# A change to a kernel

A Trainium2 kernel in raw Bass for eight cores. Each change is traced through the code before it is run; then its result is given, and at the end why.

## The inputs

From the reference program:

~~~python
D_MODEL = 1024
BATCH = 8
SEQ = 2048
DEPTH = 2
W_POOL = D_MODEL // 2
W_SSM = D_MODEL // 2
W_LRU = D_MODEL // 2
W_GMLP = D_MODEL // 2
N_BRANCH = 4
W_BRANCH = D_MODEL // 2
POOL_WINDOWS = (2, 4, 8, 16)
POOL_GROUPS = 4
POOL_GC = W_POOL // POOL_GROUPS
SSM_H = 16
SSM_G = W_SSM // SSM_H
SSM_P = 64
SSM_DT_MIN = 1e-3
SSM_DT_MAX = 1e-1
LRU_BLOCKS = 8
LRU_BC = W_LRU // LRU_BLOCKS
LRU_C = 8.0
CONV_W = 4
GMLP_CHUNK = 128
GMLP_GROUPS = 4
GMLP_GC = W_GMLP // GMLP_GROUPS
D_FF = 4 * D_MODEL
D_IN = W_POOL + W_SSM + 2 * W_LRU + 2 * W_GMLP
SPLITS = (W_POOL, W_POOL + W_SSM, W_POOL + W_SSM + W_LRU, W_POOL + W_SSM + 2 * W_LRU)
EPS = 1e-6
def setup_inputs(seed: int = 0) -> dict:
    key = jax.random.key(seed)
    it = iter(jax.random.split(key, 48))
    nk = lambda: next(it)
    f32 = jnp.float32
    def nrm(shape, scale):
        return jax.random.normal(nk(), shape, f32) * scale
    def gain(shape):
        return 1.0 + 0.05 * jax.random.normal(nk(), shape, f32)
    Dp = DEPTH
    n_idx = jnp.arange(SSM_P, dtype=f32)
    lam_re = -0.5 + 0.01 * jax.random.normal(nk(), (Dp, 2, SSM_G, SSM_P), f32)
    lam_im = jnp.pi * n_idx + 0.01 * jax.random.normal(nk(), (Dp, 2, SSM_G, SSM_P), f32)
    log_dt = jax.random.uniform(nk(), (Dp, 2, SSM_G), f32, np.log(SSM_DT_MIN), np.log(SSM_DT_MAX))
    a0 = jax.random.uniform(nk(), (Dp, 2, W_LRU), f32, 0.9, 0.999)
    s0 = a0 ** (1.0 / LRU_C)
    lru_lam = jnp.log(s0) - jnp.log1p(-s0)
    return {
        'x': nrm((BATCH, SEQ, D_MODEL), 1.0),
        'c': nrm((BATCH, D_MODEL), 1.0),
        'ada_w': nrm((Dp, D_MODEL, 6 * D_MODEL), 0.5 * D_MODEL ** -0.5),
        'ada_b': nrm((Dp, 6 * D_MODEL), 0.02),
        'norm1_g': gain((Dp, D_MODEL)),
        'w_in': nrm((Dp, D_MODEL, D_IN), D_MODEL ** -0.5),
        'pool_w': nrm((Dp, POOL_GROUPS, POOL_GC, POOL_GC), POOL_GC ** -0.5),
        'pool_scale': gain((Dp, W_POOL)),
        'ssm_lam_re': lam_re,
        'ssm_lam_im': lam_im,
        'ssm_log_dt': log_dt,
        'ssm_b_re': nrm((Dp, SSM_G, SSM_P, SSM_H), (2 * SSM_H) ** -0.5),
        'ssm_b_im': nrm((Dp, SSM_G, SSM_P, SSM_H), (2 * SSM_H) ** -0.5),
        'ssm_c_re': nrm((Dp, 2, SSM_G, SSM_H, SSM_P), (2 * SSM_P) ** -0.5),
        'ssm_c_im': nrm((Dp, 2, SSM_G, SSM_H, SSM_P), (2 * SSM_P) ** -0.5),
        'ssm_d': nrm((Dp, W_SSM), 0.5),
        'ssm_glu_w': nrm((Dp, W_SSM, W_SSM), W_SSM ** -0.5),
        'ssm_glu_b': nrm((Dp, W_SSM), 0.02),
        'lru_conv_w': nrm((Dp, CONV_W, W_LRU), CONV_W ** -0.5),
        'lru_conv_b': nrm((Dp, W_LRU), 0.02),
        'lru_wa': nrm((Dp, 2, LRU_BLOCKS, LRU_BC, LRU_BC), LRU_BC ** -0.5),
        'lru_ba': nrm((Dp, 2, W_LRU), 0.02),
        'lru_wx': nrm((Dp, 2, LRU_BLOCKS, LRU_BC, LRU_BC), LRU_BC ** -0.5),
        'lru_bx': nrm((Dp, 2, W_LRU), 0.02),
        'lru_lam': lru_lam,
        'gmlp_norm_g': gain((Dp, W_GMLP)),
        'gmlp_ws': nrm((Dp, GMLP_GROUPS, GMLP_CHUNK, GMLP_CHUNK), 0.5 * GMLP_CHUNK ** -0.5),
        'gmlp_bs': gain((Dp, GMLP_GROUPS, GMLP_CHUNK)),
        'w_branch': nrm((Dp, N_BRANCH, W_BRANCH, D_MODEL), W_BRANCH ** -0.5),
        'w_gate': nrm((Dp, D_MODEL, N_BRANCH * D_MODEL), D_MODEL ** -0.5),
        'b_gate': nrm((Dp, N_BRANCH * D_MODEL), 0.02),
        'w_out': nrm((Dp, D_MODEL, D_MODEL), D_MODEL ** -0.5),
        'norm2_g': gain((Dp, D_MODEL)),
        'w_ff1': nrm((Dp, D_MODEL, D_FF), D_MODEL ** -0.5),
        'w_ff2': nrm((Dp, D_FF, D_MODEL), D_FF ** -0.5),
        'final_g': gain((D_MODEL,)),
    }
~~~

## The kernel

This version passes the check below. Parts that the changes do not touch are left out, as marked.

~~~python
import itertools
import numpy as np
from contextlib import ExitStack
import concourse.bass as bass
import concourse.mybir as mybir
from concourse.bass_utils import run_bass_kernel_spmd
F32 = mybir.dt.float32
BF16 = mybir.dt.bfloat16
I32 = mybir.dt.int32
AF = mybir.ActivationFunctionType
ALU = mybir.AluOpType
L = 2048
D = 1024
DEPTH = 2
# ... lines 15 to 23 left out
        self.sem = stack.enter_context(nc.semaphore(name))
# ... lines 25 to 29 left out
    def mark(self, *event):
        self.count += self.step
        self.counted[(self.name,) + event] = self.count
        return self.step
# ... lines 34 to 39 left out
    def wait_ge(self, flag, *event):
        value = flag.at(*event)
        if value > self.passed.get(flag.name, 0):
            self.e.wait_ge(flag.sem, value)
            self.passed[flag.name] = value
# ... lines 45 to 51 left out
    def f32(self, cols):
        a = self.ap[:, self.top:self.top + cols]
        self.top += cols
        self.peak = max(self.peak, self.top)
        assert self.top <= self.words, f"arena overflow {self.top} > {self.words}"
        return a
# ... lines 58 to 63 left out
def weights_in(nc):
    dram_in = lambda name, shape: nc.dram_tensor(name, list(shape), F32, kind="ExternalInput").ap()
    x_d = dram_in("x", [L, D])
    cb_d = dram_in("cb", [8, 128])
    pm_d = dram_in("pm", [128, 20 * 128])
    Wd = []
    for l in range(DEPTH):
        Wd.append(dict(
# ... lines 72 to 75 left out
            ssc=dram_in(f"ssc{l}", [128, 3 * 64]),
# ... lines 77 to 94 left out
def plan_sbuf(A):
    B = Bufs()
    B.ident = A.f32(128)
    B.onesb = A.bf16(128)
    B.pcol = [A.f32(PVROWS) for _ in range(DEPTH)]
    B.modt = [A.f32(48) for _ in range(DEPTH)]
    B.modA = [A.f32(16) for _ in range(DEPTH)]
    B.cond = A.f32(8)
    B.epsc = A.f32(1)
    B.halfpi = A.f32(1)
    B.onec = A.f32(1)
    B.magicc = A.f32(1)
    B.signs = A.f32(2)
    B.quarter = A.f32(1)
    B.turnsc = A.f32(2)
    B.ident3 = A.bf16(192)
    h_top = A.top
    B.hT = A.bf16(8 * L).rearrange("p (c t) -> p c t", c=8)
    x_top = A.top
    B.xT = A.f32(8 * L).rearrange("p (c t) -> p c t", c=8)
    top = A.top
    fixed = top + 16384
    def rms_bufs(R):
        R.rt = A.f32(512)
# ... lines 119 to 125 stand in the diff
    B.cbt = A.f32(128)
    B.xtok = [A.f32(D) for _ in range(3)]
    assert A.top <= fixed
    A.top = front
    B.zt = A.bf16(4 * L).rearrange("p (c i k) -> p c i k", c=4, i=8)
    B.s_rms = Bufs()
    rms_bufs(B.s_rms)
    A.top = fixed - 2048
    B.wss = A.bf16(8 * 512).rearrange("p (k n) -> p k n", k=8)
    A.top = fixed
    B.prm = A.f32(1664)
    B.pr, B.pi = [B.prm[:, i * 576:(i + 1) * 576].rearrange("p (n t) -> p n t", n=64) for i in range(2)]
    B.fre, B.fim, B.phi8, B.rho8 = [B.prm[:, 1152 + i * 64:1216 + i * 64] for i in range(4)]
    B.iot = B.prm[:, 1408:1664]
    B.ssb = A.f32(256).rearrange("p (v g h) -> p v g h", v=2, g=8)
    B.scc = A.f32(512).rearrange("p (v d g h) -> p v d g h", v=2, d=2, g=8)
    B.c1b = A.bf16(256).rearrange("p (d g h) -> p d g h", d=2, g=8)
    B.ssd = A.f32(32)
    B.dm = A.f32(128).rearrange("p (g h) -> p g h", g=8)
    B.bb = [A.f32(256).rearrange("p (d g h) -> p d g h", d=2, g=8) for _ in range(2)]
    B.bx = A.bf16(16 * 240).rearrange("p (d g m) -> p d g m", d=2, g=8)
    scr = A.top
    B.tv = [A.f32(1024) for _ in range(2)]
    B.BTo = A.bf16(16 * 192).rearrange("p (n m) -> p n m", n=16)
    B.Cst = [A.bf16(16 * 128).rearrange("p (n m) -> p n m", n=16) for _ in range(2)]
    B.kst = [A.bf16(128).rearrange("p (g h) -> p g h", g=8) for _ in range(2)]
    prep_end = A.top
    B.angs = [B.BTo.rearrange("p n m -> p (n m)")[:, i * 1024:(i + 1) * 1024] for i in range(2)]
    A.top = scr
    B.ssc = A.f32(192).rearrange("p (i n) -> p i n", i=3)
    B.par = [A.f32(64) for _ in range(6)]
    B.pw = [A.f32(576).rearrange("p (n t) -> p n t", n=64) for _ in range(4)]
    B.iot_i = A.f32(256)
    assert A.top <= prep_end
    A.top = prep_end
    A.top = fixed
    B.wgm = A.bf16(8 * 1024).rearrange("p (k n) -> p k n", k=8)
    B.wpo = A.bf16(8 * 512).rearrange("p (k n) -> p k n", k=8)
    B.pmb = A.bf16(20 * 128).rearrange("p (g v t) -> p g v t", g=4, v=5)
    B.pwb = A.bf16(4 * 128).rearrange("p (g d) -> p g d", g=4)
    B.gng = A.f32(512)
    B.gws = A.bf16(4 * 128).rearrange("p (g q) -> p g q", g=4)
    B.gbs = A.bf16(512)
    mix2 = A.top
    A.top = x_top
    B.U = [A.bf16(8 * 256).rearrange("p (g k) -> p g k", g=8) for _ in range(2)]
    B.BT = [A.bf16(16 * 192).rearrange("p (n m) -> p n m", n=16) for _ in range(2)]
    B.Ca = [A.bf16(16 * 128).rearrange("p (n m) -> p n m", n=16) for _ in range(2)]
    B.Cb = [A.bf16(16 * 128).rearrange("p (n m) -> p n m", n=16) for _ in range(2)]
    B.Ml = A.bf16(32 * 128).rearrange("p (g m) -> p g m", g=32)
    B.rho = A.f32(64)
    B.cosT = [A.bf16(1024) for _ in range(2)]
    B.sinT = [A.bf16(1024) for _ in range(2)]
    B.xa = [A.bf16(1024) for _ in range(2)]
    B.xs = [A.bf16(1024) for _ in range(2)]
    B.yast = [A.bf16(512), A.bf16(512)]
    assert A.top <= top, (A.top, top)
    A.top = top
    B.G = [A.bf16(1024).rearrange("p (g k) -> p g k", g=4) for _ in range(2)]
    B.Pp = [[A.bf16(4 * 258).rearrange("p (g k) -> p g k", g=4) for _ in range(2)] for _ in range(2)]
    B.guT = A.bf16(4 * L).rearrange("p (c t) -> p c t", c=4)
    B.gv = A.f32(8 * 512).rearrange("p (n c) -> p n c", n=8)
    B.utok = A.bf16(16 * 512).rearrange("p (n c) -> p n c", n=16)
    B.vn = [A.bf16(512), A.bf16(512)]
    assert A.top <= fixed, (A.top, fixed)
    A.top = mix2
    B.ygt = [A.bf16(1024).rearrange("p (g k) -> p g k", g=4) for _ in range(2)]
    B.pooled = [A.bf16(512) for _ in range(2)]
    B.gsq = A.f32(512)
    B.ssq = A.f32(16)
    B.ydst = [A.bf16(512).rearrange("p (g q) -> p g q", g=4) for _ in range(2)]
    A.top = x_top
    B.ygT = A.bf16(4 * L).rearrange("p (c i k) -> p c i k", c=4, i=8)
    B.wgl = A.bf16(4 * 512).rearrange("p (k n) -> p k n", k=4)
    B.sg = [A.f32(512), A.f32(512)]
    B.ybst = [A.bf16(L) for _ in range(2)]
    B.macc = B.xT
    A.top = top
    B.zrp = A.f32(L + 4)
    B.xc = A.f32(L)
    B.xcb = A.bf16(L)
    B.rr, B.ii, B.a2, B.hsum = [A.f32(L) for _ in range(4)]
    B.ycst = A.bf16(L)
    B.cl, B.cl2, B.lt1, B.lt2 = A.f32(8), A.f32(8), A.f32(8), A.f32(8)
    B.yk = A.bf16(4 * L).rearrange("p (c t) -> p c t", c=4)
    B.sgt = [A.f32(512), A.f32(512)]
    B.mtmp = [A.f32(512), A.f32(512)]
    B.wgb = [A.bf16(8 * 128).rearrange("p (k n) -> p k n", k=8) for _ in range(3)]
    B.wbb = [A.bf16(4 * 128).rearrange("p (k n) -> p k n", k=4) for _ in range(3)]
    B.wlr = [A.bf16(8 * 256).rearrange("p (k n) -> p k n", k=8) for _ in range(2)]
    B.lbd = A.bf16(16 * 128).rearrange("p (i c) -> p i c", i=16)
    A.top = top
    B.mrg = A.bf16(8 * L).rearrange("p (c t) -> p c t", c=8)
    B.xin = [A.f32(L) for _ in range(2)]
    B.wob = [A.bf16(8 * 128).rearrange("p (k n) -> p k n", k=8) for _ in range(2)]
    A.top = h_top
    B.h2 = A.bf16(8 * 1024).rearrange("p (c t) -> p c t", c=8)
    B.w1b = [A.bf16(8 * 512).rearrange("p (k n) -> p k n", k=8) for _ in range(2)]
    A.top = top
    B.w2b = [A.bf16(16 * 128).rearrange("p (k n) -> p k n", k=16) for _ in range(3)]
    B.f1 = A.bf16(16 * 1024).rearrange("p (c t) -> p c t", c=16)
    B.fsq = [A.f32(512), A.f32(512)]
    A.top += 512
    B.f_rms = Bufs()
    rms_bufs(B.f_rms)
    assert A.top == fixed
    A.top = top
    B.osq = A.bf16(8 * 512).rearrange("p (c t) -> p c t", c=8)
    B.ort = A.f32(512)
    B.yn = A.f32(8 * 512).rearrange("p (c t) -> p c t", c=8)
    B.otok = [A.f32(D), A.f32(D)]
    return B
def emit_program(table):
    nc = bass.Bass("TRN2", target_bir_lowering=False)
    x_d, cb_d, pm_d, Wd = weights_in(nc)
# ... lines 241 to 245 left out
    prm_d = nc.dram_tensor("prmscr", [DEPTH, 128, 1664], F32, kind="Internal").ap()
    bt_d = nc.dram_tensor("btscr", [DEPTH, 4, 128, 3072], BF16, kind="Internal").ap()
    c_d = nc.dram_tensor("cscr", [DEPTH, 4, 2, 128, 2048], BF16, kind="Internal").ap()
    k_d = nc.dram_tensor("kscr", [DEPTH, 32, 16, 15, 16], BF16, kind="Internal").ap()
    ang_d = nc.dram_tensor("angscr", [DEPTH, 16, 128, 1024], BF16, kind="Internal").ap()
    counted = {}
    with ExitStack() as st:
        AW = 53000
        arena_t = st.enter_context(nc.sbuf_tensor("arena", [128, AW], F32))
        A = Arena(arena_t[:], AW)
        banks = [st.enter_context(nc.psum_tensor(f"ps{i}", [128, 512], F32))[:] for i in range(8)]
        block = st.enter_context(nc.Block())
        B = plan_sbuf(A)
        flag = lambda name, step=1: Flag(nc, st, name, table, counted, step)
        joined = {e: flag("join_" + e) for e in ("pe", "act", "dve", "pool", "sp")}
# ... lines 261 to 263 left out
        pv_tr = flag("pv_tr")
        pcol_ok = flag("pcol_ok")
# ... lines 266 to 278 stand in the diff
        r_xn = flag("r_xn")
        h_ok = flag("h_ok")
# ... lines 281 to 288 left out
        sc_in = flag("sc_in", 16)
# ... lines 290 to 292 left out
        prm_out = flag("prm_out", 16)
# ... lines 294 to 297 left out
        a_pw = flag("a_pw")
# ... lines 299 to 302 left out
        a_c = flag("a_c")
        a_km = flag("a_km")
        a_k = flag("a_k")
        a_tx = flag("a_tx")
        a_ta = flag("a_ta")
        a_fr = flag("a_fr")
# ... lines 309 to 311 left out
        k_out = flag("k_out", 16)
# ... lines 313 to 360 left out
        def join(P, who, stage):
            P.e.drain().then_inc(joined[who].sem, joined[who].mark(stage))
            for other in joined:
# ... lines 364 to 370 stand in the diff
            if k < 8:
                return [("gu", (k - 4) * 4 + j) for j in range(4)] + [("sv", 2 * (k - 5) + j) for j in range(2) if k > 4]
# ... lines 373 to 380 left out
        def pe_rms(P, l, which, tt, R):
# ... lines 382 to 384 left out
            for c in range(8):
                mm = P.e.matmul(banks[0], lhsT=B.onesb, rhs=R.sq[:, c, :], start=c == 0, stop=c == 7)
# ... lines 387 to 405 stand in the diff
            for i in range(2 * (s - 3), 2 * (s - 2)) if 3 <= s <= 6 else []:
                P.wait_ge(a_bx, l, q)
                if i >= 2:
                    P.wait_ge(a_bt, l, q, i - 2)
                elif q > 0:
                    P.wait_ge(a_k, l, q - 1) if i == 0 else P.wait_ge(a_bt, l, q - 1, 7)
                elif l > 0:
                    P.wait_ge(joined["dve"], ("merge", 0))
                for h in range(2):
                    d, g = (i * 2 + h) // 8, (i * 2 + h) % 8
                    blk0 = 0 if d == 0 else 7
                    mm = pe.matmul(pb[i % 2][:, h * 192:(h + 1) * 192], lhsT=B.bx[:, d, g, blk0 * 16:blk0 * 16 + 128], rhs=B.ident3, start=True, stop=True)
                mm.then_inc(a_btm.sem, a_btm.mark(l, q, i))
            if s == 6:
                P.wait_ge(a_c1, l, q)
                P.wait_ge(a_bt, l, q, 6)
                for g in range(8):
                    pe.matmul(pb[0][:, g * 32:g * 32 + 16], lhsT=B.bx[:, 0, g, 0:128], rhs=B.c1b[:, 0, g, :], start=True, stop=False)
                    pe.matmul(pb[0][:, g * 32:g * 32 + 16], lhsT=B.bx[:, 1, g, 0:128], rhs=B.c1b[:, 1, g, :], start=False, stop=True)
                    mm = pe.matmul(pb[0][0:112, g * 32 + 16:g * 32 + 32], lhsT=B.bx[:, 1, g, 128:240], rhs=B.c1b[:, 1, g, :], start=True, stop=True)
                mm.then_inc(a_km.sem, a_km.mark(l, q))
        def pe_front(P, l):
            pe = P.e
            def zs_tile(tt):
                P.wait_ge(w_in, l, "wss")
                P.wait_ge(h_ok, l, 0, tt)
                for j in range(4):
                    i = tt * 4 + j
                    if i >= 3:
                        P.wait_ge(p_act if i % 2 == 1 else p_dve, l, "zs", i - 3)
# ... lines 436 to 453 stand in the diff
                    pe_state(P, l, k)
                if k >= 3 and k % 2 == 1:
# ... lines 456 to 460 left out
        def pe_fill(P, l, kind, n):
# ... lines 462 to 466 left out
            if kind == "utok":
                P.wait_ge(w_po, l)
                for kc in range(8):
                    mm = pe.matmul(bank, lhsT=B.hT[:, kc, n * 128:(n + 1) * 128], rhs=B.wpo[:, kc, :], start=kc == 0, stop=kc == 7)
            elif kind == "gv":
                P.wait_ge(w_gm, l)
                for kc in range(8):
                    mm = pe.matmul(bank, lhsT=B.hT[:, kc, n * 128:(n + 1) * 128], rhs=B.wgm[:, kc, 512:1024], start=kc == 0, stop=kc == 7)
            elif kind == "gu":
                P.wait_ge(w_gm, l)
                j, tt = n % 4, n // 4
                for kc in range(8):
                    mm = pe.matmul(bank, lhsT=B.wgm[:, kc, j * 128:(j + 1) * 128], rhs=B.hT[:, kc, tt * 512:(tt + 1) * 512], start=kc == 0, stop=kc == 7)
            elif kind == "sv":
# ... lines 481 to 483 left out
                for g in range(4):
                    pe.matmul(bank[:, g * 128:(g + 1) * 128], lhsT=B.vn[n % 2][:, g * 128:(g + 1) * 128], rhs=B.gws[:, g, :], start=True, stop=False)
                    mm = pe.matmul(bank[:, g * 128:(g + 1) * 128], lhsT=B.onesb[0:1, :], rhs=B.gbs[0:1, g * 128:(g + 1) * 128], start=False, stop=True)
            elif kind == "po":
# ... lines 488 to 490 left out
                for n4 in range(4):
                    nt = tt * 4 + n4
                    srcs = [ns for ns in (nt - 1, nt, nt + 1) if 0 <= ns < 16]
                    for i, ns in enumerate(srcs):
                        v = 0 if ns == nt - 1 else 2 if ns == nt + 1 else 3 if nt == 0 else 4 if nt == 15 else 1
                        mm = pe.matmul(bank[:, n4 * 128:(n4 + 1) * 128], lhsT=B.utok[:, ns, g * 128:(g + 1) * 128], rhs=B.pmb[:, g, v, :], start=i == 0, stop=i == len(srcs) - 1)
            else:
# ... lines 498 to 500 left out
                mm = pe.matmul(bank, lhsT=B.pwb[:, g, :], rhs=B.pooled[n % 2], start=True, stop=True)
            mm.then_inc(p_mm.sem, p_mm.mark(l, kind, n))
        def pe_state(P, l, u):
# ... lines 504 to 509 left out
            for v in range(2):
                for g in range(4):
                    g8 = (B4 % 2) * 4 + g
                    mm = pe.matmul(banks[v * 2 + g // 2][:, (g % 2) * 256:(g % 2 + 1) * 256], lhsT=B.BT[q % 2][:, d * 8 + g8, v * 64:v * 64 + 128], rhs=B.U[q % 2][:, g8, :], start=True, stop=True)
                mm.then_inc(s_x.sem, s_x.mark(l, u) if v == 1 else s_x.mark(l, u, "X"))
        def pe_output(P, l, b):
# ... lines 516 to 522 left out
            for g in range(4):
# ... lines 524 to 526 left out
                for d in range(2):
                    pe.matmul(dst, lhsT=B.Ca[q % 2][:, d * 8 + g8], rhs=B.Pp[d][0][:, g, 1:257], start=False, stop=False)
                    mm = pe.matmul(dst, lhsT=B.Cb[q % 2][:, d * 8 + g8], rhs=B.Pp[d][1][:, g, 1:257], start=False, stop=d == 1)
                mm.then_inc(s_y.sem, s_y.mark(l, b) if g == 3 else s_y.mark(l, b, g))
        def pe_glu(P, l):
# ... lines 532 to 534 left out
            for i in range(16):
# ... lines 536 to 538 left out
                for kc in range(4):
                    mm = pe.matmul(banks[6 + i % 2], lhsT=B.wgl[:, kc, ob * 128:(ob + 1) * 128], rhs=B.ygT[:, kc, 2 * ti:2 * ti + 2, :].rearrange("p i k -> p (i k)"), start=kc == 0, stop=kc == 3)
                mm.then_inc(glu_mm.sem, glu_mm.mark(l, i))
        def pe_tile(P, l, t):
# ... lines 543 to 547 left out
            for kc in range(8):
                mm = pe.matmul(banks[4 + t % 2], lhsT=B.wgb[w % 3][:, kc, :], rhs=B.hT[:, kc, tt * 512:(tt + 1) * 512], start=kc == 0, stop=kc == 7)
# ... lines 550 to 553 left out
            for kc in range(4):
                mm = pe.matmul(banks[6 + t % 2], lhsT=B.wbb[w % 3][:, kc, :], rhs=B.yk[:, kc, tt * 512:(tt + 1) * 512], start=kc == 0, stop=kc == 3)
            mm.then_inc(m_mm.sem, m_mm.mark(l, "proj", t))
        def pe_lru_in(P, l, j, part):
            P.wait_ge(w_lr[j % 2], l, j)
            for tt in range(4):
# ... lines 560 to 563 left out
                for kc in range(8):
                    mm = P.e.matmul(banks[tt], lhsT=B.wlr[j % 2][:, kc, part * 128:(part + 1) * 128], rhs=B.hT[:, kc, tt * 512:(tt + 1) * 512], start=kc == 0, stop=kc == 7)
# ... lines 566 to 575 left out
        def pe_merge(P, l):
# ... lines 577 to 595 left out
            for do in range(8):
                P.wait_ge(wo_in[do % 2], l, do)
                for tt in range(4):
# ... lines 599 to 601 left out
                    for kc in range(8):
                        P.wait_ge(m_mrg, l, kc, tt)
                        mm = pe.matmul(banks[i % 4], lhsT=B.wob[do % 2][:, kc, :], rhs=B.mrg[:, kc, tt * 512:(tt + 1) * 512], start=kc == 0, stop=kc == 7)
                    mm.then_inc(m_mm.sem, m_mm.mark(l, "out", i))
        def pe_program(pe):
            P = Prog(pe)
            P.wait_ge(consts, "all")
            for l in range(DEPTH):
                P.wait_ge(pv_in, l)
                pe.transpose(out=banks[l][:, 0:128], in_=B.pvt[l][:, 0, :], identity=B.ident)
                pe.transpose(out=banks[l][:, 128:160], in_=B.pvt[l][0:32, 1, :], identity=B.ident[0:32, 0:32]).then_inc(pv_tr.sem, pv_tr.mark(l))
# ... lines 613 to 634 stand in the diff
                join(P, "pe", ("zs", l))
                pe_mix(P, l)
# ... lines 637 to 643 left out
                for p in range(4):
                    hf = p // 2
                    for fc in range(16):
                        fi = p * 4 + fc // 4
                        P.wait_ge(w1_in[fi % 2], l, fi)
                        for t2 in range(2):
# ... lines 650 to 653 left out
                            for kc in range(8):
                                mm = pe.matmul(banks[2 + g % 3], lhsT=B.w1b[fi % 2][:, kc, fc % 4 * 128:(fc % 4 + 1) * 128], rhs=B.h2[:, kc, t2 * 512:(t2 + 1) * 512], start=kc == 0, stop=kc == 7)
                            mm.then_inc(f_mm.sem, f_mm.mark(l, "f1", g))
                    for do in range(8):
                        di = p * 8 + do
                        P.wait_ge(w2_in[di % 3], l, di)
                        for t2 in range(2):
# ... lines 661 to 663 left out
                            for fc in range(16):
                                P.wait_ge(f_dve, l, "f1", (p * 16 + fc) * 2 + t2)
                                mm = pe.matmul(banks[5 + o % 2], lhsT=B.w2b[di % 3][:, fc, :], rhs=B.f1[:, fc, t2 * 512:(t2 + 1) * 512], start=fc == 0, stop=fc == 15)
                            mm.then_inc(f_mm.sem, f_mm.mark(l, "x", o))
                            if o == 17:
# ... lines 669 to 676 stand in the diff
                for c in range(8):
                    mm = pe.matmul(banks[0], lhsT=B.onesb, rhs=B.osq[:, c, :], start=c == 0, stop=c == 7)
                mm.then_inc(o_pe.sem, o_pe.mark("sum", tt))
                P.wait_ge(o_dve, "yn", tt)
                for n4 in range(4):
                    n = tt * 4 + n4
                    for cg in range(2):
                        bank = banks[2 + (n * 2 + cg) % 4]
                        if n >= 2:
                            P.wait_ge(o_act if cg == 0 else o_dve, "ot", n - 2)
                        for c4 in range(4):
                            tr = pe.transpose(out=bank[:, c4 * 128:(c4 + 1) * 128], in_=B.yn[:, cg * 4 + c4, n4 * 128:(n4 + 1) * 128], identity=B.ident)
                        tr.then_inc(o_pe.sem, o_pe.mark("tr", n, cg))
        def act_rms_sq(P, l, which, tt, R):
            if tt >= 1:
                P.wait_ge(r_sum, l, which, tt - 1)
            P.e.activation(out=R.sq, in_=B.xT[:, :, tt * 512:(tt + 1) * 512], func=AF.Square).then_inc(r_sq.sem, r_sq.mark(l, which, tt))
        def act_rms_rt(P, l, which, tt, R):
# ... lines 695 to 697 left out
            P.e.activation(out=R.rt, in_=banks[0], func=AF.Sqrt, bias=B.epsc[:, 0:1], scale=1.0 / D).then_inc(r_rt.sem, r_rt.mark(l, which, tt))
# ... lines 699 to 726 left out
        def act_params(P, l):
# ... lines 728 to 740 left out
            act.activation(out=la, in_=ta, func=AF.Sin, scale=-TWO_PI).then_inc(a_act.sem, a_act.mark(l, "sn"))
            act.activation(out=B.phi8, in_=ta[:, :, 8], func=AF.Copy, scale=-1.0).then_inc(a_act.sem, a_act.mark(l, "phi8"))
            P.wait_ge(a_act, l, "abs")
            act.activation(out=xx, in_=xx, func=AF.Sin, scale=-TWO_PI, bias=B.halfpi[:, 0:1]).then_inc(a_act.sem, a_act.mark(l, "cs"))
        def act_prep(P, l, q, s):
            act = P.e
            pb = (banks[1], banks[7])
            for i in range(2 * (s - 3), 2 * (s - 2)) if 3 <= s <= 6 else []:
# ... lines 749 to 752 left out
                act.activation(out=B.BTo[:, 2 * i:2 * i + 2, :], in_=pb[i % 2][:, 0:384].rearrange("p (n m) -> p n m", n=2), func=AF.Copy).then_inc(a_bt.sem, a_bt.mark(l, q, i))
            if s >= 9:
                u = 4 * q + s - 9
                P.wait_ge(a_fr, l, u)
                if u % 4 < 2:
                    P.wait_ge(bt_out, l, q)
                else:
                    P.wait_ge(ang_out[u % 2], l, u - 2)
# ... lines 761 to 766 stand in the diff
                act.activation(out=B.tv[1], in_=B.tv[0], func=AF.Identity, bias=B.magicc[:, 0:1]).then_inc(a_ta.sem, a_ta.mark(l, u))
        def act_mix(P, l):
            act = P.e
            def states(u):
                b = u % 2
                for v, dst in ((0, B.xa[b]), (1, B.xs[b])):
# ... lines 773 to 778 left out
                    for h in range(2):
                        ev = act.activation(out=dst[:, h * 512:(h + 1) * 512], in_=banks[v * 2 + h], func=AF.Copy)
# ... lines 781 to 922 left out
        def act_program(act):
# ... lines 924 to 926 left out
            act.activation(out=B.cond, in_=banks[2][:, 0:8], func=AF.Silu).then_inc(cond_ok.sem, cond_ok.mark(0))
            act_params(P, 1)
# ... lines 929 to 937 stand in the diff
            full = lambda tt: slice(tt * 512, (tt + 1) * 512)
            half = lambda tt: slice((tt % 2) * 512, (tt % 2 + 1) * 512)
            for l in range(DEPTH):
# ... lines 941 to 974 left out
            for tt in range(4):
                if tt > 0:
                    P.wait_ge(o_pe, "sum", tt - 1)
                act.activation(out=B.osq, in_=B.xT[:, :, full(tt)], func=AF.Square).then_inc(o_act.sem, o_act.mark("sq", tt))
# ... lines 979 to 981 left out
                act.activation(out=B.ort, in_=banks[0], func=AF.Sqrt, bias=B.epsc[:, 0:1], scale=1.0 / D).then_inc(o_act.sem, o_act.mark("rt", tt))
                for n4 in range(4):
# ... lines 984 to 987 left out
                    act.activation(out=B.otok[n % 2][:, 0:512], in_=banks[2 + (n * 2) % 4], func=AF.Copy).then_inc(o_act.sem, o_act.mark("ot", n))
        def dve_rms(P, l, which, tt, R, mods=()):
# ... lines 990 to 994 left out
            for c in range(8):
# ... lines 996 to 998 left out
                    P.wait_ge(h_ok, l, which, tt - 1)
# ... lines 1000 to 1010 stand in the diff
                for j in (1, 3):
# ... lines 1012 to 1014 left out
            mods = range(24) if l + 1 < DEPTH else []
            for tt in range(4):
                dve_rms(P, l, 0, tt, B.s_rms)
# ... lines 1018 to 1029 stand in the diff
            ins.then_inc(a_dve.sem, a_dve.mark(*event))
            P.wait_ge(a_dve, *event)
        def dve_params(P, l):
            dve = P.e
            dt, lrdt, th, t1, t2, phi = B.par
            la, xx, ta, mg = B.pw
            lr, li = B.ssc[:, 0], B.ssc[:, 1]
            fre, fim = B.fre, B.fim
            step = itertools.count()
            then = lambda ins: dve_then(P, ins, l, "par", next(step))
            tt_ = lambda o, a, b, op: then(dve.tensor_tensor(out=o, in0=a, in1=b, op=op))
            over_t = lambda a: a.unsqueeze(2).to_broadcast([128, 64, 9])
            if l + 1 < DEPTH:
                P.wait_ge(prm_out, l + 1)
            else:
                P.wait_ge(a_pool, "iota")
                then(dve.tensor_copy(out=B.iot, in_=B.iot_i.bitcast(I32)))
            tau = B.iot[:, 0:9].unsqueeze(1).to_broadcast([128, 64, 9])
            P.wait_ge(a_act, l, "dt")
            tt_(lrdt, lr, dt, ALU.mult)
            dve.tensor_tensor(out=la, in0=over_t(lrdt), in1=tau, op=ALU.mult).then_inc(a_dve.sem, a_dve.mark(l, "la"))
            tt_(th, li, dt, ALU.mult)
            then(dve.tensor_scalar(out=t1, in0=th, scalar1=1.0 / TWO_PI, scalar2=MAGIC, op0=ALU.mult, op1=ALU.add))
            then(dve.tensor_scalar(out=t2, in0=th, scalar1=1.0 / TWO_PI, scalar2=None, op0=ALU.mult))
            then(dve.scalar_tensor_tensor(out=phi, in0=t1, scalar=MAGIC, in1=t2, op0=ALU.subtract, op1=ALU.subtract))
            then(dve.tensor_scalar(out=phi, in0=phi, scalar1=-1.0, scalar2=None, op0=ALU.mult))
            tt_(xx, over_t(phi), tau, ALU.mult)
            then(dve.tensor_scalar(out=ta, in0=xx, scalar1=MAGIC, scalar2=None, op0=ALU.add))
            dve.scalar_tensor_tensor(out=ta, in0=ta, scalar=MAGIC, in1=xx, op0=ALU.subtract, op1=ALU.subtract).then_inc(a_dve.sem, a_dve.mark(l, "fr"))
            P.wait_ge(a_act, l, "cs")
            tt_(B.pr, mg, xx, ALU.mult)
            tt_(B.pi, mg, la, ALU.mult)
            tt_(t1, lr, lr, ALU.mult)
            tt_(t2, li, li, ALU.mult)
            tt_(t1, t1, t2, ALU.add)
            then(dve.reciprocal(out=t1, in_=t1))
            then(dve.tensor_scalar(out=th, in0=B.pr[:, :, 1], scalar1=-1.0, scalar2=None, op0=ALU.add))
            tt_(fre, th, lr, ALU.mult)
            tt_(t2, B.pi[:, :, 1], li, ALU.mult)
            tt_(fre, fre, t2, ALU.add)
            tt_(fre, fre, t1, ALU.mult)
            tt_(fim, B.pi[:, :, 1], lr, ALU.mult)
            tt_(t2, th, li, ALU.mult)
            tt_(fim, fim, t2, ALU.subtract)
            dve.tensor_tensor(out=fim, in0=fim, in1=t1, op=ALU.mult).then_inc(a_pw.sem, a_pw.mark(l))
            P.wait_ge(a_pw, l)
        def dve_prep(P, l, q, s):
# ... lines 1077 to 1104 left out
            elif s < 3:
                d = s - 1
                tv = [t.rearrange("p (g j h) -> p g j h", g=8, j=8) for t in B.tv]
# ... lines 1108 to 1118 left out
                bx = dve.tensor_tensor(out=B.bx[:, d, :, blk0 * 16:blk0 * 16 + 128].rearrange("p g (j h) -> p g j h", j=8), in0=tv[0], in1=tv[1], op=ALU.add)
                bx.then_inc(a_bx.sem, a_bx.mark(l, q) if d == 1 else a_bx.mark(l, q, 0))
                P.wait_ge(a_bx, l, q) if d == 1 else P.wait_ge(a_bx, l, q, 0)
            elif s < 7:
                w, d = (s - 3) // 2, (s - 3) % 2
                tv = [t.rearrange("p (g j h) -> p g j h", g=8, j=8) for t in B.tv]
# ... lines 1125 to 1130 left out
                dve.tensor_tensor(out=tv[0], in0=prb, in1=c1 if w == 0 else c2, op=ALU.mult).then_inc(a_dve.sem, a_dve.mark(l, q, s, "m"))
                tt_(tv[1], pib, c2 if w == 0 else c1, ALU.mult)
                dve.tensor_tensor(out=B.Cst[w][:, d * 8:d * 8 + 8].rearrange("p n (i h) -> p n i h", i=8), in0=tv[0], in1=tv[1], op=ALU.add if w == 0 else ALU.subtract).then_inc(a_c.sem, a_c.mark(l, q, w, d))
                P.wait_ge(a_c, l, q, w, d)
            elif s == 7:
                bank = banks[1].rearrange("p (g e h) -> p g e h", g=16, e=2)[:, 0:8]
                P.wait_ge(a_km, l, q)
                if q > 0:
                    P.wait_ge(k_out, l, q - 1, 14)
                dve.tensor_tensor(out=B.kst[0], in0=B.dm, in1=bank[:, :, 0, :], op=ALU.add).then_inc(a_k.sem, a_k.mark(l, q, 0))
                dve.tensor_copy(out=B.kst[1][0:112], in_=bank[0:112, :, 1, :]).then_inc(a_k.sem, a_k.mark(l, q))
            if s >= 9:
# ... lines 1143 to 1156 stand in the diff
                    dve_unit(P, l, k - 1)
                for kind, n in fill_at(k) if k < 16 else []:
# ... lines 1159 to 1212 left out
        def dve_tile(P, l, t):
            dve = P.e
            w, b, tt = t // 4, t % 2, t % 4
            nb, dch = w // 8, w % 8
# ... lines 1217 to 1307 left out
        def mod_scale(P, l, last):
            P.wait_ge(mod_add, l, last)
            pc = B.pcol[l]
            for i, (s, g) in enumerate(((8, R_N1G), (32, R_N2G))):
                P.e.scalar_tensor_tensor(out=B.modA[l][:, i * 8:i * 8 + 8], in0=B.modt[l][:, s:s + 8], scalar=1.0, in1=pc[:, g:g + 8], op0=ALU.add, op1=ALU.mult).then_inc(
                    mod_add.sem, mod_add.mark(l, "A", i))
        def dve_program(dve):
# ... lines 1315 to 1319 left out
            dve.memset(B.quarter[0:64], 0.25)
            dve.memset(B.quarter[64:128], 0.0)
# ... lines 1322 to 1325 left out
            for l in range(DEPTH):
                P.wait_ge(pv_tr, l)
                dve.tensor_copy(out=B.pcol[l], in_=banks[l][:, 0:PVROWS]).then_inc(pcol_ok.sem, pcol_ok.mark(l))
            P.wait_ge(pcol_ok, 1)
            dve.tensor_copy(out=B.ident3[:, 0:128], in_=B.ident).then_inc(pcol_ok.sem, pcol_ok.mark("id3"))
# ... lines 1331 to 1346 stand in the diff
            full = lambda tt: slice(tt * 512, (tt + 1) * 512)
            for l in range(DEPTH):
# ... lines 1349 to 1396 left out
        def lru_weights(P, l, j):
            if j >= 2:
                P.wait_ge(u_mm, l, "zg", j - 2, 3)
            P.e.dma_start(out=B.wlr[j % 2], in_=Wd[l]["wlr"][j].rearrange("p (k n) -> p k n", k=8)).then_inc(w_lr[j % 2].sem, w_lr[j % 2].mark(l, j))
        def merge_weights(P, l, w):
# ... lines 1402 to 1404 left out
            P.e.dma_start(out=B.wgb[b], in_=Wd[l]["wgate"][k, dch].rearrange("p (k n) -> p k n", k=8)).then_inc(wg_in[b].sem, wg_in[b].mark(l, w, "g"))
            P.e.dma_start(out=B.wbb[b], in_=Wd[l]["wbr"][k, dch].rearrange("p (k n) -> p k n", k=4)).then_inc(wg_in[b].sem, wg_in[b].mark(l, w))
        def pool_program(pool):
# ... lines 1408 to 1412 left out
            pool.memset(B.onec, 1.0)
            pool.memset(B.magicc, MAGIC)
            P.wait_ge(consts, "ones")
            pool.affine_select(out=B.ident, in_=B.ident, pattern=[[-1, 128]], compare_op=ALU.is_equal, fill=0.0, base=0, channel_multiplier=1).then_inc(consts.sem, consts.mark("id"))
            pool.drain().then_inc(consts.sem, consts.mark("all"))
# ... lines 1418 to 1423 stand in the diff
                W = Wd[l]
                if l == 0:
# ... lines 1426 to 1429 left out
                    P.wait_ge(prm_out, 0)
# ... lines 1431 to 1433 left out
                    P.wait_ge(k_out, 0, 3, 14)
# ... lines 1435 to 1497 left out
        def mod_weights(P, l, n):
            nb = 5 if l == 0 else 3
            if n >= nb:
                P.wait_ge(mod_mm, l, n - nb)
            P.e.dma_start(out=B.awq[n % nb], in_=Wd[l]["adaw"][:, n * 256:(n + 1) * 256].rearrange("(kc p) n -> p kc n", p=128)).then_inc(aq_in[n % nb].sem, aq_in[n % nb].mark(l, n))
        def sp_prep_in(P, l, q):
            if q > 0:
                P.wait_ge(a_c, l, q - 1, 1, 1)
            P.e.dma_start(out=B.ssb, in_=Wd[l]["ssb"].rearrange("p (v g h) -> p v g h", v=2, g=32)[:, :, q * 8:q * 8 + 8, :]).then_inc(sb_in.sem, sb_in.mark(l, q))
            P.e.dma_start(out=B.scc, in_=Wd[l]["sscc"].rearrange("p (v d n h) -> p v d n h", v=2, d=2, n=32)[:, :, :, q * 8:q * 8 + 8, :]).then_inc(sC_in.sem, sC_in.mark(l, q))
        def sp_prep(P, l, q, s):
            if s in (4, 6):
                w = s // 2 - 2
                P.wait_ge(a_c, l, q, w, 1)
                P.e.dma_start(out=c_d[l, q, w], in_=B.Cst[w].rearrange("p n m -> p (n m)")).then_inc(c_out[w].sem, c_out[w].mark(l, q))
            if s == 6:
                if q < 3:
# ... lines 1515 to 1528 stand in the diff
            P.wait_ge(c_out[1], l, 3)
            P.wait_ge(k_out, l, 3, 14)
# ... lines 1531 to 1543 left out
        def sp_y(P, l, nb):
            for tt in range(4):
                if nb > 0:
                    P.wait_ge(m_mm, l, "proj", (nb * 8 - 1) * 4 + tt)
                P.e.dma_start(out=B.yk[:, :, tt * 512:(tt + 1) * 512], in_=y_d[BRANCHES[nb], :, :, tt * 512:(tt + 1) * 512]).then_inc(y_in[tt].sem, y_in[tt].mark(l, nb))
        def sp_program(sp):
            P = Prog(sp)
            for l in range(DEPTH):
                sp.dma_start(out=B.pvt[l][:, 0, :], in_=Wd[l]["pv"][0:128, :]).then_inc(pv_in.sem, pv_in.mark(l, "lo"))
                sp.dma_start(out=B.pvt[l][0:32, 1, :], in_=Wd[l]["pv"][128:160, :]).then_inc(pv_in.sem, pv_in.mark(l))
                P.wait_ge(pv_in, l)
            sp.dma_start(out=B.cbt[0:8, :], in_=cb_d).then_inc(cb_in.sem, cb_in.mark(0))
# ... lines 1556 to 1574 stand in the diff
                W = Wd[l]
                for c in range(8):
                    sp.dma_start(out=xs_d[c], in_=B.xT[:, c, :]).then_inc(xs_out.sem, xs_out.mark(l, c))
                for n in range(24) if l == 0 else []:
                    for s in steps_at(24 + n):
                        sp_prep(P, 0, s // 13, s % 13)
                for j in range(4):
                    P.wait_ge(p_act if j % 2 == 0 else p_dve, l, "zs", 12 + j)
                    sp.dma_start(out=zs_d[j * 8:(j + 1) * 8].rearrange("g h i k -> (g h) (i k)"), in_=B.zt[:, j].rearrange("p i k -> p (i k)")).then_inc(zs_out.sem, zs_out.mark(l, j))
# ... lines 1584 to 1587 left out
                join(P, "sp", ("zs", l))
                sp_units(P, l, 0)
                sp_angles(P, l, 0)
                sp.dma_start(out=B.rho, in_=prm_d[l, :, 1344:1408]).then_inc(rho_in.sem, rho_in.mark(l))
                sp_angles(P, l, 1)
                for j in range(8):
                    sp.dma_start(out=B.Ml[j * 16:(j + 1) * 16].rearrange("h g (i x) -> h g i x", i=8), in_=k_d[l, :, :, 7 - j:15 - j, :].rearrange("g h i x -> h g i x")).then_inc(ml_in.sem, ml_in.mark(l, j))
# ... lines 1595 to 1758 left out
~~~

## The check

Each version is built for the chip and then run in the instruction-level simulator with its race detector on. The run must end, and the outputs must be finite and agree with the reference within bounds. A version can fail by a data race, a semaphore race, a deadlock, NaN or inf, wrong values, a read of memory that it has not written, or a refusal by the build. The simulator fills memory that was never written with NaN and refuses most reads of bytes that still belong to an earlier tile. The race detector takes semaphore waits and drains, with what follows from them, as order. Queue order serves between TensorE's matmuls and transposes, except in the row-tile case below; on another engine it does not order a compute instruction's write after an earlier compute instruction's read, whatever the distance. It also counts as data races, when nothing orders them, two engines on one PSUM bank and 32-partition quadrant, reads included; two matmuls from different row tiles of one tiling mode into one bank and quadrant; and two Pool instructions in which different Q7 cores both read or both write the same 16 partitions, the cores being counted from each operand's start partition. A wait on an engine's compute instruction covers its earlier compute instructions. Most reads of SBUF or PSUM bytes last written under another tensor's name are refused, padding included.

## Change 1, to the kernel above

~~~diff
--- before.py
+++ after.py
@@ -119,7 +119,6 @@
         R.tmp = [A.f32(512), A.f32(512)]
         R.sq = A.bf16(8 * 512).rearrange("p (c t) -> p c t", c=8)
     B.awq = [A.f32(8 * 256).rearrange("p (k n) -> p k n", k=8) for _ in range(3)]
-    B.mrow = [A.f32(256) for _ in range(2)]
     front = A.top
     B.awq += [A.f32(8 * 256).rearrange("p (k n) -> p k n", k=8) for _ in range(2)]
     B.pvt = [A.f32(256).rearrange("p (a b) -> p a b", a=2) for _ in range(DEPTH)]
@@ -266,13 +265,10 @@
         cond_ok = flag("cond_ok")
         mod_mm = flag("mod_mm")
         aq_in = [flag(f"aq_in{i}", 16) for i in range(5)]
-        mod_ev = flag("mod_ev")
-        mod_tr = flag("mod_tr")
         mod_add = flag("mod_add")
         x_in = [flag(f"x_in{i}", 16) for i in range(3)]
         x_tr = flag("x_tr")
-        x_cp_dve = flag("x_cp_dve")
-        x_cp_act = flag("x_cp_act")
+        x_cp = flag("x_cp")
         r_sq = flag("r_sq")
         r_sum = flag("r_sum")
         r_rt = flag("r_rt")
@@ -364,7 +360,7 @@
                 if other != who:
                     P.wait_ge(joined[other], stage)
         def steps_at(n):
-            return range(max(0, 2 * (n - 3)), 2 * (n - 2)) if n < 24 else range(min(52, 42 + (n - 24)), min(52, 43 + (n - 24)))
+            return range(5 * max(0, n - 4) // 4, 5 * max(0, n - 3) // 4) if n < 24 else range(25 + 9 * (n - 24) // 8, 25 + 9 * (n - 23) // 8)
         def fill_at(k):
             if k < 4:
                 return [("gv", 2 * k), ("utok", 2 * k), ("gv", 2 * k + 1), ("utok", 2 * k + 1)]
@@ -387,19 +383,11 @@
             mm.then_inc(r_sum.sem, r_sum.mark(l, which, tt))
         def pe_mod(P, l, n):
             nb = 5 if l == 0 else 3
-            if n < 24:
-                P.wait_ge(aq_in[n % nb], l, n)
-                if n > 0:
-                    P.wait_ge(mod_ev, l, n - 1)
+            P.wait_ge(aq_in[n % nb], l, n)
+            for c in range(2):
                 for kc in range(8):
-                    mm = P.e.matmul(banks[6][0:1, 0:256], lhsT=B.cond[:, kc:kc + 1], rhs=B.awq[n % nb][:, kc, :], start=kc == 0, stop=kc == 7)
-                mm.then_inc(mod_mm.sem, mod_mm.mark(l, n))
-            if n > 0:
-                P.wait_ge(mod_ev, l, n - 1)
-                for c in range(2):
-                    k = (n - 1) * 2 + c
-                    mm = P.e.matmul(banks[5][:, k:k + 1], lhsT=B.mrow[(n - 1) % 2][0:1, c * 128:(c + 1) * 128], rhs=B.onec[0:1, 0:1], start=True, stop=True)
-                mm.then_inc(mod_tr.sem, mod_tr.mark(l, n - 1))
+                    mm = P.e.matmul(banks[5][:, 2 * n + c:2 * n + c + 1], lhsT=B.awq[n % nb][:, kc, c * 128:(c + 1) * 128], rhs=B.cond[:, kc:kc + 1], start=kc == 0, stop=kc == 7)
+            mm.then_inc(mod_mm.sem, mod_mm.mark(l, n))
         def pe_prep(P, l, q, s):
             pe = P.e
             pb = (banks[1], banks[7])
@@ -436,18 +424,17 @@
                     for kc in range(8):
                         mm = pe.matmul(banks[2 + i % 3], lhsT=B.wss[:, kc, j * 128:(j + 1) * 128], rhs=B.hT[:, kc, tt * 512:(tt + 1) * 512], start=kc == 0, stop=kc == 7)
                     mm.then_inc(p_mm.sem, p_mm.mark(l, "zs", i))
-            mods = range(25) if l + 1 < DEPTH else []
+            mods = range(24) if l + 1 < DEPTH else []
             pe_rms(P, l, 0, 0, B.s_rms)
             for tt in range(4):
                 if tt < 3:
                     pe_rms(P, l, 0, tt + 1, B.s_rms)
                 for n in mods[tt * 6:tt * 6 + 6]:
                     pe_mod(P, l + 1, n)
-                    for s in steps_at(24 + n):
-                        pe_prep(P, 0, s // 13, s % 13)
+                    for m in range(n - 1 if n % 6 > 0 else n, n if n % 6 < 5 else n + 1):
+                        for s in steps_at(24 + m):
+                            pe_prep(P, 0, s // 13, s % 13)
                 zs_tile(tt)
-            for n in mods[24:]:
-                pe_mod(P, l + 1, n)
         def pe_mix(P, l):
             for k in range(18):
                 if k > 0 and k < 16:
@@ -613,22 +600,24 @@
             P.wait_ge(cb_in, 0)
             pe.transpose(out=banks[2][:, 0:8], in_=B.cbt[0:8, :], identity=B.ident[0:8, 0:8]).then_inc(pv_tr.sem, pv_tr.mark("cb"))
             P.wait_ge(cond_ok, 0)
-            for i in range(25):
+            for i in range(24):
                 pe_mod(P, 0, i)
                 if i < 16:
                     P.wait_ge(x_in[i % 3], i)
                     for cg in range(2):
                         bank = banks[(0, 2, 3, 4)[(i * 2 + cg) % 4]]
                         if i >= 2:
-                            P.wait_ge(x_cp_dve if cg == 0 else x_cp_act, i - 2)
+                            P.wait_ge(x_cp, i - 2, cg)
                         else:
                             P.wait_ge(pcol_ok, 1)
                         for c4 in range(4):
                             c = cg * 4 + c4
                             tr = pe.transpose(out=bank[:, c4 * 128:(c4 + 1) * 128], in_=B.xtok[i % 3][:, c * 128:(c + 1) * 128], identity=B.ident)
                         tr.then_inc(x_tr.sem, x_tr.mark(i, cg))
-                for s in steps_at(i) if i < 24 else []:
+                for s in steps_at(i - 1):
                     pe_prep(P, 0, s // 13, s % 13)
+            for s in steps_at(23):
+                pe_prep(P, 0, s // 13, s % 13)
             join(P, "pe", "setup")
             for l in range(DEPTH):
                 pe_front(P, l)
@@ -669,8 +658,8 @@
                                 pe_rms(P, l, 1, 2, B.f_rms)
                             if o == 22:
                                 pe_rms(P, l, 1, 3, B.f_rms)
-                            if l + 1 < DEPTH and o % 16 < 13:
-                                pe_prep(P, l + 1, p, o % 16)
+                            if l + 1 < DEPTH and 1 <= o % 16 < 14:
+                                pe_prep(P, l + 1, p, o % 16 - 1)
                 join(P, "pe", ("mlp", l))
             for tt in range(4):
                 P.wait_ge(o_act, "sq", tt)
@@ -761,6 +750,14 @@
                 act.activation(out=B.angs[u % 2], in_=B.tv[1], func=AF.Sin, scale=B.turnsc[:, u % 2:u % 2 + 1]).then_inc(a_sin.sem, a_sin.mark(l, u))
             if 8 <= s < 12:
                 u = 4 * q + s - 8
+                n0 = (u % 2) * 32 + (u // 2) * 4
+                if u % 4 > 0:
+                    P.wait_ge(a_fr, l, u - 1)
+                else:
+                    P.wait_ge(a_c, l, q, 1, 1)
+                for g in range(4):
+                    tx = act.activation(out=B.tv[0][:, g * 256:(g + 1) * 256], in_=B.iot, func=AF.Identity, scale=B.phi8[:, n0 + g:n0 + g + 1], bias=B.quarter[:, 0:1])
+                    tx.then_inc(a_tx.sem, a_tx.mark(l, u) if g == 3 else a_tx.mark(l, u, g))
                 P.wait_ge(a_tx, l, u)
                 if u % 4 > 0:
                     P.wait_ge(a_sin, l, u - 1)
@@ -929,9 +926,9 @@
             for n in range(24):
                 if n == 2:
                     act_params(P, 0)
-                if n < 16:
-                    P.wait_ge(x_tr, n, 1)
-                    act.activation(out=B.xT[:, 4:8, n * 128:(n + 1) * 128], in_=banks[(0, 2, 3, 4)[(n * 2 + 1) % 4]].rearrange("p (c t) -> p c t", c=4), func=AF.Copy).then_inc(x_cp_act.sem, x_cp_act.mark(n))
+                for cg in range(2) if n < 16 else []:
+                    P.wait_ge(x_tr, n, cg)
+                    act.activation(out=B.xT[:, cg * 4:cg * 4 + 4, n * 128:(n + 1) * 128], in_=banks[(0, 2, 3, 4)[(n * 2 + cg) % 4]].rearrange("p (c t) -> p c t", c=4), func=AF.Copy).then_inc(x_cp.sem, x_cp.mark(n, cg))
                 for s in steps_at(n):
                     act_prep(P, 0, s // 13, s % 13)
             join(P, "act", "setup")
@@ -1000,11 +997,6 @@
                 a = (8 if which == 1 else 0) + c
                 dve.scalar_tensor_tensor(out=R.tmp[c % 2], in0=B.xT[:, c, sl], scalar=B.modA[l][:, a:a + 1], in1=R.rt, op0=ALU.mult, op1=ALU.mult).then_inc(
                     r_xn.sem, r_xn.mark(l, which, tt, c))
-        def dve_mod(P, l, n):
-            P.wait_ge(mod_mm, l, n)
-            if n >= 2:
-                P.wait_ge(mod_tr, l, n - 2)
-            P.e.tensor_copy(out=B.mrow[n % 2][0:1, :], in_=banks[6][0:1, 0:256]).then_inc(mod_ev.sem, mod_ev.mark(l, n))
         def dve_front(P, l):
             dve = P.e
             def zs_out_(tt):
@@ -1018,12 +1010,11 @@
                 if tt > 0:
                     zs_out_(tt - 1)
                 for n in mods[tt * 6:tt * 6 + 6]:
-                    dve_mod(P, l + 1, n)
                     for s in steps_at(24 + n):
                         dve_prep(P, 0, s // 13, s % 13)
             zs_out_(3)
             if l + 1 < DEPTH:
-                P.wait_ge(mod_tr, l + 1, 23)
+                P.wait_ge(mod_mm, l + 1, 23)
                 dve.tensor_tensor(out=B.modt[l + 1], in0=banks[5][:, 0:48], in1=B.pcol[l + 1][:, R_ADAB:R_ADAB + 48], op=ALU.add).then_inc(mod_add.sem, mod_add.mark(l + 1, "sum"))
                 mod_scale(P, l + 1, "sum")
         def dve_then(P, ins, *event):
@@ -1143,14 +1134,6 @@
                 u = 4 * q + s - 9
                 P.wait_ge(a_ta, l, u)
                 dve.scalar_tensor_tensor(out=B.tv[1], in0=B.tv[1], scalar=MAGIC, in1=B.tv[0], op0=ALU.subtract, op1=ALU.subtract).then_inc(a_fr.sem, a_fr.mark(l, u))
-            if 8 <= s < 12:
-                u = 4 * q + s - 8
-                n0 = (u % 2) * 32 + (u // 2) * 4
-                if u % 4 > 0:
-                    P.wait_ge(a_fr, l, u - 1)
-                for g in range(4):
-                    tx = dve.tensor_scalar(out=B.tv[0][:, g * 256:(g + 1) * 256], in0=B.iot, scalar1=B.phi8[:, n0 + g:n0 + g + 1], scalar2=B.quarter[:, 0:1], op0=ALU.mult, op1=ALU.add)
-                    tx.then_inc(a_tx.sem, a_tx.mark(l, u) if g == 3 else a_tx.mark(l, u, g))
         def dve_mix(P, l):
             for k in range(17):
                 if k > 0:
@@ -1331,16 +1314,11 @@
             dve.tensor_scalar(out=B.ident3[:, 128:192], in0=B.ident[:, 0:64], scalar1=-1.0, scalar2=None, op0=ALU.mult).then_inc(pcol_ok.sem, pcol_ok.mark("id3n"))
             P.wait_ge(pcol_ok, "id3n")
             dve_params(P, 1)
+            dve_params(P, 0)
             for n in range(24):
-                if n == 2:
-                    dve_params(P, 0)
-                dve_mod(P, 0, n)
-                if n < 16:
-                    P.wait_ge(x_tr, n, 0)
-                    dve.tensor_copy(out=B.xT[:, 0:4, n * 128:(n + 1) * 128], in_=banks[(0, 2, 3, 4)[(n * 2) % 4]].rearrange("p (c t) -> p c t", c=4)).then_inc(x_cp_dve.sem, x_cp_dve.mark(n))
                 for s in steps_at(n):
                     dve_prep(P, 0, s // 13, s % 13)
-            P.wait_ge(mod_tr, 0, 23)
+            P.wait_ge(mod_mm, 0, 23)
             dve.tensor_tensor(out=B.modt[0], in0=banks[5][:, 0:48], in1=B.pcol[0][:, R_ADAB:R_ADAB + 48], op=ALU.add).then_inc(mod_add.sem, mod_add.mark(0, "sum"))
             mod_scale(P, 0, "sum")
             join(P, "dve", "setup")
@@ -1418,6 +1396,10 @@
             pool.iota(B.iot_i.bitcast(I32), pattern=[[1, 256]], base=0, channel_multiplier=0).then_inc(a_pool.sem, a_pool.mark("iota"))
             pool_pads(P, 0)
             for n in range(24):
+                if 3 <= n < 16:
+                    P.wait_ge(x_tr, n - 3, 1)
+                if n < 16:
+                    pool.dma_start(out=B.xtok[n % 3], in_=x_d[n * 128:(n + 1) * 128, :]).then_inc(x_in[n % 3].sem, x_in[n % 3].mark(n))
                 mod_weights(P, 0, n)
             join(P, "pool", "setup")
             for l in range(DEPTH):
@@ -1515,14 +1497,14 @@
                     sp_prep_in(P, l, q + 1)
                 P.wait_ge(a_bt, l, q, 7)
                 P.e.dma_start(out=bt_d[l, q], in_=B.BTo.rearrange("p n m -> p (n m)")).then_inc(bt_out.sem, bt_out.mark(l, q))
-            if s == 7:
-                P.wait_ge(a_k, l, q)
-                for blk in range(15):
-                    P.e.dma_start(out=k_d[l, q * 8:q * 8 + 8, :, 14 - blk, :].rearrange("g h x -> h g x"), in_=B.kst[blk // 8][blk % 8 * 16:blk % 8 * 16 + 16]).then_inc(k_out.sem, k_out.mark(l, q, blk))
             if s >= 9:
                 u = 4 * q + s - 9
                 P.wait_ge(a_sin, l, u)
                 P.e.dma_start(out=ang_d[l, u], in_=B.angs[u % 2]).then_inc(ang_out[u % 2].sem, ang_out[u % 2].mark(l, u))
+            if 8 <= s < 13:
+                P.wait_ge(a_k, l, q)
+                for blk in range(3 * (s - 8), 3 * (s - 7)):
+                    P.e.dma_start(out=k_d[l, q * 8:q * 8 + 8, :, 14 - blk, :].rearrange("g h x -> h g x"), in_=B.kst[blk // 8][blk % 8 * 16:blk % 8 * 16 + 16]).then_inc(k_out.sem, k_out.mark(l, q, blk))
         def sp_prep_done(P, l):
             P.wait_ge(bt_out, l, 3)
             P.wait_ge(c_out[0], l, 3)
@@ -1556,19 +1538,13 @@
             sp.dma_start(out=B.ssc, in_=Wd[1]["ssc"].rearrange("p (i n) -> p i n", i=3)).then_inc(sc_in.sem, sc_in.mark(1))
             sp.dma_start(out=B.ssd, in_=Wd[0]["ssd"]).then_inc(sd_in.sem, sd_in.mark(0))
             sp_prep_in(P, 0, 0)
-            for n in range(27):
-                if 3 <= n < 16:
-                    P.wait_ge(x_tr, n - 3, 1)
-                if n < 16:
-                    sp.dma_start(out=B.xtok[n % 3], in_=x_d[n * 128:(n + 1) * 128, :]).then_inc(x_in[n % 3].sem, x_in[n % 3].mark(n))
-                if n == 2:
-                    P.wait_ge(a_pw, 1)
-                    sp.dma_start(out=prm_d[1], in_=B.prm).then_inc(prm_out.sem, prm_out.mark(1))
-                    sp.dma_start(out=B.ssc, in_=Wd[0]["ssc"].rearrange("p (i n) -> p i n", i=3)).then_inc(sc_in.sem, sc_in.mark(0))
-                if n == 4:
-                    P.wait_ge(a_pw, 0)
-                    sp.dma_start(out=prm_d[0], in_=B.prm).then_inc(prm_out.sem, prm_out.mark(0))
-                for s in steps_at(n - 3):
+            P.wait_ge(a_pw, 1)
+            sp.dma_start(out=prm_d[1], in_=B.prm).then_inc(prm_out.sem, prm_out.mark(1))
+            sp.dma_start(out=B.ssc, in_=Wd[0]["ssc"].rearrange("p (i n) -> p i n", i=3)).then_inc(sc_in.sem, sc_in.mark(0))
+            P.wait_ge(a_pw, 0)
+            sp.dma_start(out=prm_d[0], in_=B.prm).then_inc(prm_out.sem, prm_out.mark(0))
+            for n in range(24):
+                for s in steps_at(n):
                     sp_prep(P, 0, s // 13, s % 13)
             join(P, "sp", "setup")
             for l in range(DEPTH):
~~~

### Trace

1. The hunks in order.
   - `B.mrow` goes, so `front` drops by 512 words.
   - Flags `mod_ev` and `mod_tr` go, and `x_cp` replaces `x_cp_dve` and `x_cp_act`.
   - `steps_at` gets new ranges.
   - `pe_mod` now writes `banks[5]` columns directly.
   - `pe_front`, the setup PE loop and the MLP PE loop run `pe_prep` later.
   - `act_prep` takes over the `a_tx` instructions from DVE, as `Identity` into `B.tv[0]`.
   - ACT copies both halves of `xT`.
   - DVE loses `dve_mod` and its `xT` copy, and waits on `mod_mm` 23. `dve_params(P, 0)` moves ahead of its loop.
   - Pool issues the `xtok` loads.
   - SP spreads `k_out` over steps 8 to 12, and its setup loop is flattened.

2. Space. From `top`, three `awq` end at 6144 = `front`. Two more end at 10240, `pvt` at 10752, `cbt` at 10880 and `xtok` at 13952, under 16384. From `front`, `zt` ends at 10240 and `s_rms` (512+1024+2048) at 13824. `wss` starts at 14336, so the old exact fit becomes a 512-word gap. The assertion `A.top == fixed` sums 3072+8192+1024+512+3584 = 16384 and does not involve `mrow`. `zt` now covers `awq[3]` and `awq[4]` exactly. Those are read only in layer 0's modulation, before the setup join, and layer 1 uses `nb = 3`.

3. Do the `steps_at` ranges tile 0 to 51? n=4 gives 0..0, n=23 gives 23..24, n=24 gives 25 and n=47 gives 50..51. The bounds telescope. `steps_at(-1)` is `range(0, 0)`. The setup PE loop runs steps n at i = n+1, then `steps_at(23)`. In the front, n=0 runs nothing, n=1 runs m=0, n=5 runs m=4 and 5, and n=6 starts empty. All steps run once, inside the same group of six as on DVE.

4. `pe_mod` values. The matmul gives `awq.T @ cond`, a 128×1 column at `2n+c`, which holds modulation element `256n+128c+p`. The old code put slice `(n-1)*2+c` there, so the layout agrees. `start` at kc=0 clears the written bits of the whole bank. Is an open group hurt? Each column's eight matmuls finish before the next column starts, and the Trainium skill's PSUM page says only bits are cleared, not data, so finished columns keep their sums. Operands are fp32, 128 partitions, width 1, and legal.

5. Bank 5 ownership. Setup transposes use banks 0, 2, 3, 4, prep uses 1 and 7, rms uses 0, and zs uses 2 to 4. DVE reads bank 5 after `P.wait_ge(mod_mm, 0, 23)`, PE's last modulation matmul. Layer 1's columns are written after the setup join and read after `mod_mm` 23 of layer 1. `mod_weights` waits on `mod_mm` n-nb, now signalled by the last of the 16 matmuls that read the buffer. No reader of `mod_tr` remains in the printed lines.

6. `x_cp`. At i=2, cg=0 PE rewrites bank 0 after `x_cp` (0,0), and at cg=1 bank 2 after (0,1). i=15 waits on 13. ACT waits on `x_tr` (n,cg) before each read. For i<2, bank 0 is covered by `pcol_ok` 1 and bank 2 by `cond_ok`. Later readers of `xT` come after the setup join.

7. `xtok` on Pool. Pool n=0 issues x then `awq`; n=3 waits on `x_tr` (0,1), and PE reaches that after `aq_in` 0 and `x_in` 0. Each slot flag has one load in flight, since PE waited on the previous one before transposing. Pool's n=5 waits on `x_tr` 2 and `mod_mm` 0, neither needing Pool beyond n=2. No cycle.

8. Setup parameters. ACT does n=0 and 1, then `act_params(P, 0)`. DVE does layer 1, then waits on `prm_out` 1, which SP sends after `a_pw` 1. SP then loads `ssc` for layer 0, and neither chain needs PE beyond x tiles already allowed. `prm_out` 0 follows `a_pw` 0. ACT at n waits for PE steps issued at i=n+1; PE there needs only `x_cp` n-1. No circle.

9. The moved `a_tx`. At s=8, u=4q, ACT waits on `a_c` (l,q,1,1), DVE's last step-6 instruction, so DVE's reads of `tv[0]` at steps 3 to 6 are finished. Step 7 on DVE uses `kst`, `dm` and the bank only. For u=4q+1, ACT waits on `a_fr` u-1; DVE reached that after `a_ta` u-1, so ACT's own earlier read of `tv[0]` is also ordered. ACT waits on `a_tx` before reading back. At the end, DVE's next write to `tv[0]` follows `a_ta` 4q+3, awaited at step 12.

10. Who wrote `iot`, `phi8` and `quarter` for ACT? `iot` and `quarter` come from DVE before `a_c`. ACT's own `phi8` precedes "cs", which DVE awaited before `a_pw`. For layer 1, DVE reads the same reloaded `prm` before `a_c`; the reload lines are left out. `Identity` computes `scale*in+bias`, which equals the former mult and add up to rounding. `[128, 1]` scale and bias operands are legal on ScalarE by the Trainium skill's activation page.

11. Handshake cycle? DVE step 9 waits on `a_ta` from ACT step 8. ACT step 9 waits on `a_fr` from DVE step 9, does Sin, then tx for the next u. The chain advances strictly. `a_tx` has one incrementing engine.

12. `k_out`. Steps 8 to 12 cover blocks 0-2 up to 12-14, all after `a_k` (l,q). DVE step 7 of q+1 waits on block 14 of q. That is the full count, and no later quarter's DMA can be in flight then. SP step 12 needs `a_sin` of unit 4q+3, which needs DVE step 12 of q, earlier than step 7 of q+1.

13. The MLP lag. PE now runs step s at o%16 = s+1, after its output matmuls. DVE step 7 waits for `a_km`, issued at o=7. If its x-adds lead its prep, PE at o=7 needs at most an earlier add. Could `pe_rms` at o=22 precede step 5 while ACT sits in step 5 before its square? ACT's MLP order is left out, so this stays the one open point; nothing printed shows the cycle.

14. Forecast: no printed line yields a race, a wrong value or a cycle. The riskiest new access, ACT's write of `tv[0]`, is closed by `P.wait_ge(a_c, l, q, 1, 1)` and `P.wait_ge(a_fr, l, u - 1)`. The residual risk is a hang in the MLP through unseen ACT order. A pass is expected.

Verdict before the run: it passes the check (chance of passing: 80 in 100).

### Result

The version passed the check. It also gave the right result on a Trainium2 chip.

## Why change 1 passed

A near version deadlocked:

~~~text
DeadlockException: Deadlock detected!
simulate(): machine quiescent with 5 timeline(s) still parked — deadlock:
  Core 0: ACT waits for PE, PE waits for ACT.
  Core 0: ACT is stuck at I-14501 (EventSemaphore, just before kernel.py:741): a_btm (Sem156) is 18 and must be >= 19. PE I-934 (Matmult, kernel.py:405) would add 1, but comes 38 instructions after I-896, where PE is stuck; 45 more instructions would add to it.
  Core 0: PE is stuck at I-896 (EventSemaphore, just before kernel.py:425): p_act (Sem141) is 0 and must be >= 1. ACT I-14523 (Activation, kernel.py:700) would add 1, but comes 22 instructions after I-14501, where ACT is stuck; 211 more instructions would add to it.
[cut]
~~~

From that version to this one:

~~~diff
--- before.py
+++ after.py
@@ -432,9 +432,8 @@
                 for n in mods[tt * 6:tt * 6 + 6]:
                     pe_mod(P, l + 1, n)
-                    for s in steps_at(23 + n):
-                        pe_prep(P, 0, s // 13, s % 13)
+                    for m in range(n - 1 if n % 6 > 0 else n, n if n % 6 < 5 else n + 1):
+                        for s in steps_at(24 + m):
+                            pe_prep(P, 0, s // 13, s % 13)
                 zs_tile(tt)
-            for s in steps_at(47) if l + 1 < DEPTH else []:
-                pe_prep(P, 0, s // 13, s % 13)
         def pe_mix(P, l):
             for k in range(18):
@@ -618,4 +617,6 @@
                 for s in steps_at(i - 1):
                     pe_prep(P, 0, s // 13, s % 13)
+            for s in steps_at(23):
+                pe_prep(P, 0, s // 13, s % 13)
             join(P, "pe", "setup")
             for l in range(DEPTH):
~~~

The easiest place to break was PE's lag of one `n` in `pe_front`. ACT, from its place in the message, runs a group's prep before it empties that group's `zs` banks. PE must therefore issue all the group's prep matmuls before `zs_tile(tt)`, which at odd i from 3 on waits on `p_act`.

The near version ran `steps_at(23 + n)`. For n = 0 to 5 that stops at `steps_at(28)`, so `steps_at(29)`, which is step 30 (q = 2, s = 4), fell behind `zs_tile(0)`. At s = 4 PE issues i = 2 and 3. Before them `a_btm` holds 8 + 8 + 2 = 18, and i = 2 makes 19. The message shows those values: ACT is parked on "18 and must be >= 19", while PE is parked on `p_act` "0 and must be >= 1", the i = 3 wait for `zs` 0. ACT's increment lies 22 instructions past its stop and PE's 38 past its own, so neither can proceed.

The line that keeps it right is `for m in range(n - 1 if n % 6 > 0 else n, n if n % 6 < 5 else n + 1):`. At n = 5 it gives m = 4 and 5, so step 30 precedes `zs_tile(0)`; n = 6 gives nothing. The deciding rule, a circular wait across in-order streams, comes from the code and the message.

The trace in hindsight. Step 3 decided it: it ran n = 5 and n = 6 and found the steps "inside the same group of six as on DVE". It did not say why the group matters: `zs_tile` follows and waits on `p_act`, so the real hang was avoided without being named.

Step 8 is false where it says "PE there needs only `x_cp` n-1": `pe_prep` there also waits on `a_bx` and `a_bt`, and at s = 6 on `a_c1`. PE's `a_bt` waits are on ACT too, but each is on a tile whose matmuls PE has already issued. Step 5 leaves bank 1 out of the setup transposes: `out=banks[l][:, 0:128]` uses it for l = 1. Its conclusion on bank 5 still holds.

The reload of `prm` in step 10 and the MLP order of ACT in step 13 rested on left-out lines. The passing run settles the hang doubted in step 13.

To carry over. When one engine's share of a software pipeline is delayed by a slot, check at each group boundary that the delayed work still comes before the next wait for an increment that the engine consuming it makes only after that work.
